# A change to a kernel

A Trainium2 kernel in Tile. Each change is traced through the code before it is run; then its result is given, and at the end why.

## The inputs

From the reference program:

~~~python
D_MODEL = 2048
BATCH = 1
SEQ = 512
DEPTH = 2
HEAD_DIM = 128
RET_HEADS = 6
RET_W = RET_HEADS * HEAD_DIM
RET_CHUNK = 128
DIFF_HEADS = 4
DIFF_QK = HEAD_DIM // 2
DIFF_W = DIFF_HEADS * HEAD_DIM
Q_BLOCK = 128
LRU_W = 768
LRU_BLOCKS = 8
LRU_BW = LRU_W // LRU_BLOCKS
CONV_W = 4
LRU_C = 8.0
D_MIX = RET_W + DIFF_W + LRU_W
SPLIT_SIZES = (RET_W, RET_W, RET_W, RET_W,
               DIFF_W, DIFF_W, DIFF_W, DIFF_W,
               LRU_W, LRU_W)
D_IN = sum(SPLIT_SIZES)
ROPE_THETA = 10000.0
EPS = 1e-6
kernel_name = "hybrid_retention_diffattn_rglru_block"
_drawn_inputs = setup_inputs
def setup_inputs(seed: int = 0) -> dict:
    key = jax.random.key(seed)
    ks = jax.random.split(key, 20)
    f32 = jnp.float32
    x = jax.random.normal(ks[0], (BATCH, SEQ, D_MODEL), f32)
    positions = jnp.broadcast_to(jnp.arange(SEQ, dtype=jnp.int32), (BATCH, SEQ))
    pre_norm_g = 1.0 + 0.05 * jax.random.normal(ks[1], (DEPTH, D_MODEL), f32)
    w_in = jax.random.normal(ks[2], (DEPTH, D_MODEL, D_IN), f32) * (D_MODEL ** -0.5)
    diff_lambda_q1 = 0.1 * jax.random.normal(ks[3], (DEPTH, DIFF_QK), f32)
    diff_lambda_k1 = 0.1 * jax.random.normal(ks[4], (DEPTH, DIFF_QK), f32)
    diff_lambda_q2 = 0.1 * jax.random.normal(ks[5], (DEPTH, DIFF_QK), f32)
    diff_lambda_k2 = 0.1 * jax.random.normal(ks[6], (DEPTH, DIFF_QK), f32)
    diff_subln_g = 1.0 + 0.05 * jax.random.normal(ks[7], (DEPTH, HEAD_DIM), f32)
    lru_conv_w = jax.random.normal(ks[8], (DEPTH, CONV_W, LRU_W), f32) * (CONV_W ** -0.5)
    lru_conv_b = 0.01 * jax.random.normal(ks[9], (DEPTH, LRU_W), f32)
    lru_wa = jax.random.normal(ks[10], (DEPTH, LRU_BLOCKS, LRU_BW, LRU_BW), f32) * (LRU_BW ** -0.5)
    lru_ba = 0.01 * jax.random.normal(ks[11], (DEPTH, LRU_W), f32)
    lru_wx = jax.random.normal(ks[12], (DEPTH, LRU_BLOCKS, LRU_BW, LRU_BW), f32) * (LRU_BW ** -0.5)
    lru_bx = 0.01 * jax.random.normal(ks[13], (DEPTH, LRU_W), f32)
    u = jax.random.uniform(ks[14], (DEPTH, LRU_W), f32, minval=0.9, maxval=0.999)
    s = u ** (1.0 / LRU_C)
    lru_lambda = jnp.log(s) - jnp.log1p(-s)
    w_out = jax.random.normal(ks[15], (DEPTH, D_MIX, D_MODEL), f32) * (D_MIX ** -0.5)
    post_norm_g = 1.0 + 0.05 * jax.random.normal(ks[16], (DEPTH, D_MODEL), f32)
    return {"x": x, "positions": positions, "pre_norm_g": pre_norm_g, "w_in": w_in,
            "diff_lambda_q1": diff_lambda_q1, "diff_lambda_k1": diff_lambda_k1,
            "diff_lambda_q2": diff_lambda_q2, "diff_lambda_k2": diff_lambda_k2,
            "diff_subln_g": diff_subln_g, "lru_conv_w": lru_conv_w, "lru_conv_b": lru_conv_b,
            "lru_wa": lru_wa, "lru_ba": lru_ba, "lru_wx": lru_wx, "lru_bx": lru_bx,
            "lru_lambda": lru_lambda, "w_out": w_out, "post_norm_g": post_norm_g}
def setup_inputs(seed=0):
    import zlib
    import numpy as np
    out = dict(_drawn_inputs(seed))
    spreads = {}
    factors = {'lru_ba': 49.682, 'lru_bx': 29.224}
    for name, (base, spread) in spreads.items():
        noise = np.random.default_rng([zlib.crc32(name.encode()), seed]).standard_normal(out[name].shape)
        drawn = base * np.exp(spread * noise) if base else spread * noise
        out[name] = __import__('jax').numpy.asarray(drawn.astype(out[name].dtype))
    for name, factor in factors.items():
        out[name] = (out[name] * factor).astype(out[name].dtype)
    return out
~~~

## The kernel

This version passes the check below. Parts that the changes do not touch are left out, as marked.

~~~python
import math
from collections import deque
from itertools import chain
from contextlib import ExitStack
from fractions import Fraction
import numpy as np
import concourse.bass as bass
import concourse.tile as tile
from concourse import mybir
from concourse._compat import with_exitstack
F32 = mybir.dt.float32
F32R = mybir.dt.float32r
# ... lines 13 to 16 left out
AX = mybir.AxisListType
PSUM = bass.MemoryType.PSUM
DRAM = bass.MemoryType.DRAM
P = 128
DM = 2048
S = 512
DEPTH = 2
NK = DM // P
NT = S // P
D_MIX = 2048
RET_H = 6
DIFF_H = 4
LRU_W = 768
# ... lines 30 to 44 stand in the diff
_INV_RET = [
    1065353216, 1063071321, 1061099790, 1059396409, 1057924709, 1056341746, 1054144565, 1052246229,
    1050606087, 1049189025, 1047353397, 1045237791, 1043409929, 1041830679, 1040466226, 1038387316,
# ... lines 48 to 60 left out
def _pieces(scale, bits, count):
    rest = Fraction(62831853071795864769252867665590057683943387987502, 10 ** 49) * scale
    unit = Fraction(2) ** int(rest).bit_length()
    out = []
    for _ in range(count):
        unit /= 2 ** bits
        q = rest // unit * unit
        rest -= q
# ... lines 69 to 77 stand in the diff
    V, A, G, T = nc.vector, nc.scalar, nc.gpsimd, nc.tensor
    ctx.enter_context(tc.manual_schedule(engines={mybir.EngineType.SP}))
    const = ctx.enter_context(tc.tile_pool(name="const", bufs=1))
    up = ctx.enter_context(tc.tile_pool(name="up", bufs=NU))
    wp = ctx.enter_context(tc.tile_pool(name="wp", bufs=WBUFS))
    tp = ctx.enter_context(tc.tile_pool(name="tp", bufs=8))
    pb = ctx.enter_context(tc.tile_pool(name="pb", bufs=4, space=PSUM))
    pm = ctx.enter_context(tc.tile_pool(name="pm", bufs=3, space=PSUM))
    pa = ctx.enter_context(tc.tile_pool(name="pa", bufs=1, space=PSUM))
    dp = ctx.enter_context(tc.tile_pool(name="dp", bufs=1, space=DRAM))
    uid = [0]
    def nm(s):
        uid[0] += 1
        return f"{s}_{uid[0]}"
    def U(s, dt=F32):
        return up.tile([P, S], dt, tag="u", name=nm(s))
    def tiny(s, n):
        t = tp.tile([P, 32], F32, tag="tiny", name=nm(s))
        return t[:, :n]
    def SM(s):
        return pm.tile([P, S], F32, tag="sm", name=nm(s))
# ... lines 99 to 104 stand in the diff
    mret = cmt[:, CM_RET:CM_RET + P]
    pp = []
    for l in range(DEPTH):
        pp.append(const.tile([P, PP_N], F32, name=f"pp{l}"))
    nc.scalar.dma_start(pp[0], ppar[0])
    mhalf = const.tile([P, 8], F32, name="mhalf")
    G.memset(mhalf, -0.5)
# ... lines 112 to 139 stand in the diff
        for _ in range(n):
            for g in list(side)[:1]:
                try:
                    next(g)
                except StopIteration:
                    side.remove(g)
# ... lines 146 to 192 stand in the diff
    sin_d = const.tile([P, S], F32, name="sin_d")
    magic = 12582912.0
    def tables():
        pi_ = U("posi", I32)
        nc.sync.dma_start(pi_, pos.rearrange("b s -> (b s)").partition_broadcast(P))
        nc.sync.dma_start(cpt, cp)
        nc.sync.dma_start(pp[1], ppar[1])
# ... lines 200 to 255 left out
    ssy = const.tile([P, NT, 4], F32, name="ssy")
    msy = const.tile([P, NT], F32, name="msy")
    rstd = const.tile([P, NT], F32, name="rstd")
    junk = const.tile([P, S], F32, name="junk")
    lamneg = const.tile([P, DEPTH], F32, name="lamneg")
    lruc = const.tile([P, DEPTH, LRU_T], F32, name="lruc")
    subg = const.tile([P, DEPTH], F32, name="subg")
# ... lines 263 to 266 left out
    def layer_params(l):
        lam_init = 0.8 - 0.6 * math.exp(-0.3 * l)
        lq = U("lq")
        nc.sync.dma_start(lq[:, :256], lamqk[l].partition_broadcast(P))
        d = tiny("dots", 2)
        for j in range(2):
            V.tensor_tensor(lq[:, 256 + 64 * j:320 + 64 * j], lq[:, 128 * j:128 * j + 64],
                            lq[:, 128 * j + 64:128 * j + 128], op=ALU.mult)
            V.tensor_reduce(d[:, j:j + 1], lq[:, 256 + 64 * j:320 + 64 * j], op=ALU.add, axis=AX.X)
        yield
        two = tiny("two", 8)
        V.memset(two, 2.0)
        log2e = 1.4426950408889634
        V.tensor_scalar(d, d, log2e, None, op0=ALU.mult)
        e = tiny("e", 2)
        G.tensor_tensor(e, two[:, :2], d, op=ALU.pow)
        yield
        V.tensor_tensor(lamneg[:, l:l + 1], e[:, 1:2], e[:, 0:1], op=ALU.subtract)
        V.tensor_scalar(lamneg[:, l:l + 1], lamneg[:, l:l + 1], -lam_init, None, op0=ALU.add)
        V.tensor_scalar(subg[:, l:l + 1], pp[l][:, PP_SUB:PP_SUB + 1], 1.0 - lam_init, None, op0=ALU.mult)
        lam = pp[l][:, PP_LAM:PP_LAM + LRU_T]
        na = tiny("na", LRU_T)
        V.tensor_scalar(na, lam, -1.0, None, op0=ALU.mult)
        V.tensor_tensor(na, na, lam, op=ALU.min)
        V.tensor_scalar(na, na, log2e, None, op0=ALU.mult)
        u = tiny("u", LRU_T)
        G.tensor_tensor(u, two[:, :LRU_T], na, op=ALU.pow)
        yield
        den = tiny("den", LRU_T)
        V.tensor_scalar(den, u, 2.0, None, op0=ALU.add)
        V.reciprocal(den, den)
        V.tensor_tensor(u, u, den, op=ALU.mult)
        s2 = tiny("s2", LRU_T)
        V.tensor_tensor(s2, u, u, op=ALU.mult)
        acc = tiny("acc", LRU_T)
        V.tensor_scalar(acc, s2, 1.0 / 19, 1.0 / 17, op0=ALU.mult, op1=ALU.add)
        for n in (15, 13, 11, 9, 7, 5, 3, 1):
            V.tensor_tensor(acc, acc, s2, op=ALU.mult)
            V.tensor_scalar(acc, acc, 1.0 / n, None, op0=ALU.add)
        V.tensor_tensor(acc, acc, u, op=ALU.mult)
        mn = tiny("mn", LRU_T)
        V.tensor_scalar(mn, lam, 0.0, None, op0=ALU.min)
        V.scalar_tensor_tensor(acc, acc, -2.0, mn, op0=ALU.mult, op1=ALU.add)
        V.tensor_scalar(lruc[:, l, :], acc, 8.0, None, op0=ALU.mult)
        yield
    def layer_rstd(st):
        ss = tiny("ss", NT)
        V.tensor_reduce(ss, ssx, op=ALU.add, axis=AX.X)
        rsqrt_mean(rstd, ss, DM, NT)
        yield
        ps = SM("rsb")
        for tb in range(NT):
# ... lines 319 to 325 left out
    def lead(n):
        for _ in range(n):
            yield
    def ready():
        prepared[0] = True
        yield
# ... lines 332 to 334 left out
    def rope(st, raw, dst, key, kind):
        yield from wait_ready()
# ... lines 337 to 345 left out
        (G if kind == 'ret' else V).tensor_tensor(raw, raw, t2, op=ALU.add)
# ... lines 347 to 351 left out
    def stack(st, nat, h, kind):
        lo_, hi_ = slice(0, 64), slice(64, 128)
# ... lines 354 to 372 left out
    def evac_rope(st, ps, dst, key, kind):
        raw = U("qk")
        V.tensor_tensor(raw, ps, st["rsb"], op=ALU.mult)
        side.append(rope(st, raw, dst, key, kind))
    def diff_attention(l, st):
        dv = st["dv"]
        st["dod"] = {}
        units = [(i, h) for i in range(NT) for h in range(DIFF_H)]
        s0s, s1s, wts, accs, pws = {}, {}, {}, {}, {}
        def stage_a(i, h):
# ... lines 383 to 401 left out
            for c, sums in ((0, s0s[i]), (1, s1s[i])):
                p = U("pr")
                A.activation(p[:, :n], sc[c][:, :n], AF.Exp, bias=mx[:, c:c + 1], scale=0.125,
                             accum_out=sums[:, h:h + 1])
# ... lines 406 to 411 left out
        def stage_b(i, h):
# ... lines 413 to 417 left out
            wt = U("wT")
            A.copy(wt[:, :n], ps[:, :n])
            wts[i, h] = wt
        def stage_c(i, h):
            if h == 0:
                accs[i] = pa.tile([P, S], F32, tag="acc", name=nm("acc"))
            wt = wts.pop((i, h))
# ... lines 425 to 427 left out
            if h == DIFF_H - 1:
# ... lines 429 to 432 left out
                ss = tiny("dss", 4)
# ... lines 434 to 444 left out
        for n in range(len(units) + 2):
            if n < len(units):
                stage_a(*units[n])
            if 0 <= n - 1 < len(units):
                stage_b(*units[n - 1])
            if 0 <= n - 2 < len(units):
                stage_c(*units[n - 2])
# ... lines 452 to 463 stand in the diff
        return s
    def evac_dg(st):
        def f(tb, ps):
            s = silu_gate(ps, tb, S, "dgs")
            V.scalar_tensor_tensor(s, ps, rstd[:, tb:tb + 1], s, op0=ALU.mult, op1=ALU.mult)
            st["dg"][tb] = s
        return f
    def diff_final(l, st):
        for tb in range(NT):
            V.tensor_tensor(st["dod"][tb], st["dod"][tb], st["dg"][tb], op=ALU.mult)
        yield
        for h in range(DIFF_H):
# ... lines 476 to 485 stand in the diff
        wts = []
        for g in range(2):
            raw, hi, lo = U("gwr"), U("gwh", F32R), U("gwl", F32R)
            nw = 4 * BW
            nc.sync.dma_start(raw[:BW, :nw], gw[l, hf, g])
            A.copy(hi[:BW, :nw], raw[:BW, :nw])
            V.tensor_tensor(lo[:BW, :nw], raw[:BW, :nw], hi[:BW, :nw], op=ALU.subtract)
            wts.append((hi, lo))
# ... lines 494 to 496 left out
        for j in range(3):
            t = 3 * hf + j
            lx = st["lx"][t]
# ... lines 500 to 508 left out
            lo = U("xl", F32R)
# ... lines 510 to 515 left out
        for g in range(2):
            wh, wl = wts[g]
            for b in range(4):
                ps = SM("gate")
                cols = slice(b * BW, (b + 1) * BW)
# ... lines 521 to 554 left out
    def evac_lx(st, ps, t):
        o = U("lx")
        V.tensor_tensor(o, ps, st["rsb"], op=ALU.mult)
        st["lx"][t] = o
    def evac_lg(st, ps, t):
        o = U("lg")
        V.tensor_tensor(o, ps, st["rsb"], op=ALU.mult)
        s = U("lgs")
# ... lines 563 to 579 stand in the diff
                     start=True, stop=True)
        pk = SM("rk")
        for n in range(NT - 1):
            T.transpose(pk[:, n * P:(n + 1) * P], k[:, n * P:(n + 1) * P], ident)
        sT = U("sT")
        V.scalar_tensor_tensor(sT.rearrange("p (n i) -> p n i", n=NT), ps.rearrange("p (n i) -> p n i", n=NT),
                               cpt[:, CP_KW + h:CP_KW + h + 1], mret[:, None, :].to_broadcast([P, NT, P]),
                               op0=ALU.mult, op1=ALU.mult)
        kn = U("kn")
        A.activation(kn[:, :384], pk[:, :384], AF.Identity, scale=cpt[:, CP_KD + h:CP_KD + h + 1])
# ... lines 590 to 609 left out
        A.activation(sq, po, AF.Square)
        ss = tiny("rss", 4)
        V.tensor_reduce(ss, sq.rearrange("p (n e) -> p n e", n=NT), op=ALU.add, axis=AX.X)
        V.tensor_scalar(ss, ss, cpt[:, CP_G2 + h:CP_G2 + h + 1], EPS, op0=ALU.mult, op1=ALU.add)
        f = tiny("rf", 4)
        G.tensor_tensor(f, ss, mhalf[:, :4], op=ALU.pow)
        V.tensor_scalar(f, f, cpt[:, CP_G1 + h:CP_G1 + h + 1], None, op0=ALU.mult)
        o = U("ro")
# ... lines 618 to 661 stand in the diff
            for n in range(4):
                t = U("xr")
                nc.sync.dma_start(t, src[tb * P:(tb + 1) * P, n * S:(n + 1) * S])
                st["xr"][tb, n] = t
                if n % 2:
                    yield
    def squares(st, tbs):
        for t in tbs:
            for q in range(4):
# ... lines 671 to 700 stand in the diff
        rs, y, xr = st["ry"][tb], st["y"][tb, n], st["xr"].pop((tb, n))
        if last and n == 3:
            A.activation(y, y, AF.Identity, scale=rs)
            G.tensor_tensor(y, y, xr, op=ALU.add)
        else:
            V.scalar_tensor_tensor(y, y, rs, xr, op0=ALU.mult, op1=ALU.add)
# ... lines 707 to 746 stand in the diff
                i = base + b
                if i < 6:
                    evac_lx(st, ps, i)
                else:
# ... lines 751 to 784 stand in the diff
        xts[k] = U("xT")
        nc.sync.dma_start(xts[k], xt[k * P:(k + 1) * P, :])
    def start_h(k):
        hi, lo = U("hhi", F32R), U("hlo", F32R)
        g = pp[0][:, PP_G + k:PP_G + k + 1]
# ... lines 790 to 795 stand in the diff
        for k in range(NK):
            j = int(k % NPOOL == 1)
            sq = U("xsq")
            A.activation(sq, xts[k], AF.Square)
            if j in acc:
                (V, G)[j].tensor_tensor(acc[j], acc[j], sq, op=ALU.add)
            else:
                acc[j] = sq
            if k % 2:
                yield
        ps = SM("ssx")
        for tb in range(NT):
            for j in range(2):
                T.matmul(ps[:, tb:tb + 1], lhsT=acc[j][:, tb * P:(tb + 1) * P], rhs=ones,
                         start=(j == 0), stop=(j == 1))
        V.tensor_copy(ssx[:, :, 0], ps[:, :NT])
        V.memset(ssx[:, :, 1:], 0.0)
        yield from layer_rstd(st)
# ... lines 814 to 816 left out
    for n in range(NWARM):
        T.matmul(wps, lhsT=warm[:, :P], rhs=warm, start=(n == 0), stop=(n == NWARM - 1))
    V.tensor_copy(junk[:, :1], wps[:, :1])
    for k in range(NK):
        if k % 2 == 0 and k // 2 in XLEAD:
            ensure(XLEAD[k // 2])
        if k > 1:
            load_xt(k)
        start_h(k)
# ... lines 826 to 844 stand in the diff
    f32 = np.float32
    idx = np.arange(P, dtype=np.float64)
    lg = np.log1p(-np.power(2.0, -5.0 - np.arange(RET_H)))
    cp = np.zeros((P, CP_N), f32)
    cp[:64, CP_INV] = np.array(_INV_RET, np.uint32).view(f32)
    cp[64:96, CP_INV] = np.array(_INV_DIFF, np.uint32).view(f32)
    cp[96:128, CP_INV] = np.array(_INV_DIFF, np.uint32).view(f32)
    cp[:, CP_SGN] = np.where(np.arange(P) >= 96, -1.0, 1.0)
# ... lines 853 to 863 left out
def _lru_order():
    order = []
    for hf in range(2):
# ... lines 867 to 870 left out
def _param_block(inp, lru):
    f32 = np.float32
    pp = np.zeros((DEPTH, P, PP_N), f32)
# ... lines 874 to 876 left out
    for col, name in ((PP_CB, "lru_conv_b"), (PP_BA, "lru_ba"), (PP_BX, "lru_bx"), (PP_LAM, "lru_lambda")):
        v = np.asarray(inp[name])[:, lru]
        pp[:, :, col:col + LRU_T] = v.reshape(DEPTH, LRU_T, P).transpose(0, 2, 1)
    pp[:, :, PP_SUB] = np.asarray(inp["diff_subln_g"])
    for g, name in enumerate(("lru_ba", "lru_bx")):
        for hf in range(2):
            pp[:, :BW, PP_SB + 2 * g + hf] = np.asarray(inp[name])[:, (4 * hf + 3) * BW:(4 * hf + 4) * BW]
    return pp
def _gate_blocks(inp):
# ... lines 886 to 891 stand in the diff
    return w.transpose(0, 4, 1, 3, 2, 5).reshape(d, c // S, r // (2 * P), P, 2 * S)
def kernel(**inputs):
    import concourse.bacc as _bacc
    from concourse.bass_utils import run_bass_kernel_spmd as _run
    cp, cm = _constants()
# ... lines 897 to 904 stand in the diff
        "in_xt": x[0].T,
        "in_pos": np.asarray(inputs["positions"]),
        "in_ppar": _param_block(inputs, lru),
        "in_lamqk": lam,
        "in_w_in": _chunks(w_in[:, :, cols]),
        "in_gw": _gate_blocks(inputs),
        "in_w_out": _chunks(w_out[:, rows, :]),
        "in_postg": np.asarray(inputs["post_norm_g"]),
# ... lines 913 to 917 left out
    args = [nc.dram_tensor(k, v.shape, mybir.dt.from_np(v.dtype), kind="ExternalInput").ap()
            for k, v in arrays.items()]
    args.append(nc.dram_tensor("out_0", (1, S, DM), F32, kind="ExternalOutput").ap())
# ... lines 921 to 924 left out
~~~

## The check

Each version is built for the chip and then run in the instruction-level simulator with its race detector on. The run must end, and the outputs must be finite and agree with the reference within bounds. A version can fail by a data race, a semaphore race, a deadlock, NaN or inf, wrong values, a read of memory that it has not written, or a refusal by the build. The simulator fills memory that was never written with NaN and refuses most reads of bytes that still belong to an earlier tile. Tile gives a tile its slot at its first write; tiles of one tag take their slots in the order in which the code first writes them, while other ready work may be reordered; a deadlock over slots is found when the kernel is built. The race detector takes semaphore waits and drains, with what follows from them, as order. Queue order serves between TensorE's matmuls and transposes, except in the row-tile case below; on another engine it does not order a compute instruction's write after an earlier compute instruction's read, whatever the distance. It also counts as data races, when nothing orders them, two engines on one PSUM bank and 32-partition quadrant, reads included; two matmuls from different row tiles of one tiling mode into one bank and quadrant; and two Pool instructions in which different Q7 cores both read or both write the same 16 partitions, the cores being counted from each operand's start partition. A wait on an engine's compute instruction covers its earlier compute instructions. Most reads of SBUF or PSUM bytes last written under another tensor's name are refused, padding included.

## Change 1, to the kernel above

~~~diff
--- before.py
+++ after.py
@@ -30,15 +30,16 @@
 LRU_T = LRU_W // P
 BW = 96
 EPS = 1e-6
-NU = 77
+NU = 75
 WBUFS = 3
+RBUFS = 4
 NWARM = 9
 NPOOL = 4
 LEAD, SLEAD, RLEAD = 4, 8, 6
-DEFER = 3
 HP = 300
 XLEAD = {0: 0, 1: 1, 2: 2, 4: 3, 5: 4, 6: 5}
-C_RQ, C_RV, C_RG, C_DQ, C_DK, C_DV, C_DG, C_LX = 0, 1536, 2304, 3072, 3584, 4096, 4608, 5120
+(G_DV, G_V, G_G, G_VG, G_DQ, G_DK, G_LX, G_LX1, G_LX2, G_R0, G_R1, G_R2, G_DG) = range(13)
+K_LRU, K_RET, K_DIFF = (0, 1, 8, 9, 2, 3), (10, 11, 4, 5, 12, 13), (6, 7, 14, 15)
 PP_G, PP_CW, PP_CB, PP_BA, PP_BX, PP_LAM, PP_SUB, PP_SB, PP_N = 0, 16, 40, 46, 52, 58, 64, 65, 69
 CP_INV, CP_SGN, CP_KW, CP_KD, CP_G1, CP_G2, CP_N = 0, 1, 2, 8, 14, 20, 26
 CM_ID, CM_RET, CM_DIFF, CM_N = 0, 128, 256, 768
@@ -69,9 +70,17 @@
         out.append(float(q))
     return out
 class Pass:
-    def __init__(self, form, wsrc, kts, banks, act, evac, defer=False):
-        self.form, self.wsrc, self.kts = form, wsrc, kts
-        self.banks, self.act, self.evac, self.defer = banks, act, evac, defer
+    def __init__(self, form, wsrc, act, evac):
+        self.form, self.wsrc, self.act, self.evac = form, wsrc, act, evac
+class Pair:
+    def __init__(self, w1, w2, act, sums, out1, out2):
+        self.w, self.act, self.sums, self.out = (w1, w2), act, sums, (out1, out2)
+        self.x, self.b22 = {}, {}
+A11_B11, A12_B21, S1_T1, S2_T2, S4_B22, S3_T3, A22_T4 = range(7)
+SUM_OF = {S1_T1: 0, S2_T2: 1, S4_B22: 3, S3_T3: 2}
+UNITS = ([(A11_B11, c) for c in range(4)] + [(A12_B21, c) for c in range(4)] + [(S1_T1, c) for c in range(4)]
+         + [(s, c) for c in range(4) for s in (S2_T2, S4_B22)]
+         + [(S3_T3, c) for c in range(4)] + [(A22_T4, c) for c in range(4)])
 @with_exitstack
 def tile_hybrid_trunk(ctx, tc, x, xt, pos, ppar, lamqk, w_in, gw, w_out, postg, cp, cm, out):
     nc = tc.nc
@@ -99,6 +108,9 @@
     x2 = x.rearrange("b s d -> (b s) d")
     out2 = out.rearrange("b s d -> (b s) d")
     xs = dp.tile([S, DM], F32, name="xs")
+    sums_in = [dp.tile([4, 4, 2, P, S], F32, name=f"sums_in{l}") for l in range(DEPTH)]
+    sums_out = [dp.tile([4, 4, 2, P, S], F32, name=f"sums_out{l}") for l in range(DEPTH)]
+    vg = [dp.tile([S, 3 * S], F32, name=f"vg{l}") for l in range(DEPTH)]
     cmt = const.tile([P, CM_N], F32, name="cmt")
     cpt = const.tile([P, CP_N], F32, name="cpt")
     ident = cmt[:, CM_ID:CM_ID + P]
@@ -112,28 +124,73 @@
     ones = const.tile([P, 1], F32, name="ones")
     G.memset(ones, 1.0)
     A.activation(ones, ones, AF.Identity)
-    passes = []
-    chunk_list = []
-    chunk_tiles = {}
+    units = []
+    unit_tiles = {}
     loaded = [0]
     last_copy = [None]
-    def load_chunk(i):
-        p, c = chunk_list[i]
-        raw = wp.tile([P, 2, S], F32, tag="raw", name=nm("raw"))
-        hi = wp.tile([P, 2, S], F32R, tag="whi", name=nm("whi"))
-        lo = wp.tile([P, 2, S], F32R, tag="wlo", name=nm("wlo"))
-        src = p.wsrc[c].rearrange("p (k c) -> p k c", k=2)
-        for a, b in (((0, 1), (1, 2)) if i == 0 else ((0, 2),)):
-            if i == 0:
-                load_xt(a)
-            nc.sync.dma_start(raw[:, a:b, :], src[:, a:b, :])
-            last_copy[0] = A.copy(hi[:, a:b, :], raw[:, a:b, :])
-            V.tensor_tensor(lo[:, a:b, :], raw[:, a:b, :], hi[:, a:b, :], op=ALU.subtract)
-        chunk_tiles[i] = (hi, lo)
+    def load_raw(src):
+        raw = wp.tile([P, 2, S], F32, tag="raw", name=nm("raw"), bufs=RBUFS)
+        nc.sync.dma_start(raw, src.rearrange("p (k c) -> p k c", k=2))
+        return raw
+    def split_tiles():
+        return (wp.tile([P, 2, S], F32R, tag="whi", name=nm("whi")),
+                wp.tile([P, 2, S], F32R, tag="wlo", name=nm("wlo")))
+    def split(hi, lo, raw):
+        last_copy[0] = A.copy(hi, raw)
+        V.tensor_tensor(lo, raw, hi, op=ALU.subtract)
+    def load_first(p):
+        src = p.wsrc[0].rearrange("p (k c) -> p k c", k=2)
+        raw = wp.tile([P, 2, S], F32, tag="raw", name=nm("raw"), bufs=RBUFS)
+        hi, lo = split_tiles()
+        for a in range(2):
+            load_xt(a)
+            nc.sync.dma_start(raw[:, a:a + 1, :], src[:, a:a + 1, :])
+            split(hi[:, a:a + 1, :], lo[:, a:a + 1, :], raw[:, a:a + 1, :])
+        return hi, lo
+    def load_pair_unit(p, s, c):
+        w1, w2 = p.w
+        sums = None
+        if s in SUM_OF:
+            sums = U("sh", F32R), U("sl", F32R)
+            assert (SUM_OF[s], c) in p.sums.written
+            for part in range(2):
+                nc.sync.dma_start(sums[part].bitcast(F32), p.sums.dram[SUM_OF[s], c, part])
+        hi, lo = split_tiles()
+        if s in (A11_B11, S1_T1, S2_T2, A22_T4):
+            if s == A11_B11:
+                p.x[c] = [U("wx"), U("wx")]
+                for kk in range(2):
+                    nc.sync.dma_start(p.x[c][kk], w1[c][:, kk * S:(kk + 1) * S])
+            else:
+                raw = load_raw(w2[c] if s == S1_T1 else w2[c + 4] if s == S2_T2 else w1[c + 4])
+                if s == S2_T2:
+                    p.b22[c] = raw
+                for kk in range(2):
+                    G.tensor_tensor(p.x[c][kk], p.x[c][kk], raw[:, kk, :], op=ALU.add)
+            for kk in range(2):
+                split(hi[:, kk, :], lo[:, kk, :], p.x[c][kk])
+            if s == A22_T4:
+                del p.x[c]
+        elif s == S3_T3:
+            raw, more = load_raw(w2[c]), load_raw(w2[c + 4])
+            G.tensor_tensor(raw, raw, more, op=ALU.add)
+            split(hi, lo, raw)
+        else:
+            split(hi, lo, p.b22.pop(c) if s == S4_B22 else load_raw(w1[c + 4]))
+        return hi, lo, sums
     def ensure(i):
-        while loaded[0] <= min(i, len(chunk_list) - 1):
+        while loaded[0] <= min(i, len(units) - 1):
+            n = loaded[0]
+            p, u = units[n]
             with tc.high_priority(HP):
-                load_chunk(loaded[0])
+                if isinstance(p, Pair):
+                    unit_tiles[n] = load_pair_unit(p, *u)
+                elif n == 0:
+                    unit_tiles[n] = load_first(p)
+                else:
+                    hi, lo = split_tiles()
+                    split(hi, lo, load_raw(p.wsrc[u]))
+                    unit_tiles[n] = hi, lo
             loaded[0] += 1
     side = deque()
     def pump(n=1):
@@ -146,47 +203,133 @@
     def drain():
         while side:
             pump()
-    cbase = [0]
+    ubase = [0]
     def run_pass(p):
-        nb = len(p.banks)
-        ps = {b: pb.tile([P, S], F32, tag="big", name=nm("big")) for b in p.banks}
-        nch = len(p.kts) // 2
-        base = cbase[0]
-        cbase[0] += nch
-        cnt = {b: 0 for b in p.banks}
-        total = len(p.kts) * 3
+        ps = {b: pb.tile([P, S], F32, tag="big", name=nm("big")) for b in range(4)}
+        base = ubase[0]
+        ubase[0] += 8
         def mm(c, b):
-            hi, lo = chunk_tiles[base + c]
+            hi, lo = unit_tiles[base + c]
             for kk in range(2):
-                ah, al = p.act[p.kts[2 * c + kk]]
-                for wt, at in ((hi, ah), (hi, al), (lo, ah)):
+                ah, al = p.act[2 * c + kk]
+                for n, (wt, at) in enumerate(((hi, ah), (hi, al), (lo, ah))):
                     if p.form == "A":
                         lhsT, rhs = wt[:, kk, b * P:(b + 1) * P], at
                     else:
                         lhsT, rhs = at[:, b * P:(b + 1) * P], wt[:, kk, :]
-                    T.matmul(ps[b], lhsT=lhsT, rhs=rhs, start=(cnt[b] == 0), stop=(cnt[b] == total - 1))
-                    cnt[b] += 1
-            if cnt[b] == total:
+                    T.matmul(ps[b], lhsT=lhsT, rhs=rhs, start=(c == kk == n == 0), stop=(c == 7 and kk == 1 and n == 2))
+            if c == 7:
                 with tc.high_priority(HP):
                     p.evac(b, ps[b])
-        order = []
-        rest = 0
-        if p.defer:
-            order += [(c, b) for c in range(DEFER) for b in p.banks[:2]]
-            order += [(c, b) for b in p.banks[2:] for c in range(DEFER)]
-            rest = DEFER
-        tail = nch - (2 if nb == 4 else 3)
-        for c in range(rest, tail):
-            order += [(c, b) for b in p.banks]
-        for b in p.banks:
-            order += [(c, b) for c in range(tail, nch)]
+        order = [(c, b) for c in range(6) for b in range(4)]
+        order += [(c, b) for b in range(4) for c in (6, 7)]
         for n, (c, b) in enumerate(order):
-            ensure(base + max(c, n // nb) + 2)
+            ensure(base + max(c, n // 4) + 2)
             mm(c, b)
             if n % 2 == 1:
                 pump()
-        for c in range(nch):
-            del chunk_tiles[base + c]
+        for c in range(8):
+            del unit_tiles[base + c]
+    def run_pair(p):
+        base = ubase[0]
+        ubase[0] += len(UNITS)
+        ps, c1, c5 = {}, {}, {}
+        lo_, hi_ = slice(0, 256), slice(256, 512)
+        def stationary(s, c, kk, part, sums):
+            if s in SUM_OF:
+                return sums[part][:, kk * 256:(kk + 1) * 256]
+            k = 2 * c + kk + (0 if s == A11_B11 else 8)
+            return p.act[k][part][:, hi_ if s == A22_T4 else lo_]
+        def evac(s, t, x):
+            o1, o2 = p.out
+            if s == A11_B11:
+                c1[t] = U("c1")
+                A.copy(c1[t], x)
+            elif s == A12_B21:
+                e = U("e")
+                V.tensor_tensor(e, x, c1[t], op=ALU.add)
+                o1(t, e)
+            elif s == S1_T1:
+                c5[t] = U("c5")
+                A.copy(c5[t], x)
+            elif s == S2_T2:
+                V.tensor_tensor(c1[t], x, c1[t], op=ALU.subtract)
+                V.tensor_tensor(c5[t], c5[t], c1[t], op=ALU.add)
+            elif s == S4_B22:
+                e = U("e")
+                V.tensor_tensor(e, x, c5[t], op=ALU.add)
+                o2(t, e)
+            elif s == S3_T3:
+                V.tensor_tensor(c5[t], c5[t], x, op=ALU.subtract)
+                V.tensor_tensor(c1[t], x, c1[t], op=ALU.subtract)
+                o2(2 + t, c5.pop(t))
+            else:
+                V.tensor_tensor(c1[t], x, c1[t], op=ALU.add)
+                o1(2 + t, c1.pop(t))
+        for n, (s, c) in enumerate(UNITS):
+            ensure(base + n + 3)
+            hi, lo, sums = unit_tiles.pop(base + n)
+            for t in range(2):
+                if c == 0:
+                    ps[s, t] = pb.tile([P, S], F32, tag="big", name=nm("big"))
+                for kk in range(2):
+                    ah, al = (stationary(s, c, kk, part, sums)[:, t * P:(t + 1) * P] for part in range(2))
+                    for m, (wt, at) in enumerate(((hi, ah), (hi, al), (lo, ah))):
+                        T.matmul(ps[s, t], lhsT=at, rhs=wt[:, kk, :], start=(c == kk == m == 0),
+                                 stop=(c == 3 and kk == 1 and m == 2))
+                if c == 3:
+                    with tc.high_priority(HP):
+                        evac(s, t, ps.pop((s, t)))
+            pump(2)
+    class Sums:
+        def __init__(self, dram, f):
+            self.dram, self.f, self.made, self.written = dram, f, {}, set()
+        def make(self, c, n, eng):
+            f, made = self.f, self.made
+            t = made[c, n] = U("sf")
+            def minus(dst, a, b):
+                if isinstance(a, tuple):
+                    eng.tensor_tensor(dst, a[0], b, op=ALU.subtract)
+                    eng.tensor_tensor(dst, dst, a[1], op=ALU.add)
+                else:
+                    eng.tensor_tensor(dst, a, b, op=ALU.subtract)
+            for kk in range(2):
+                cols = slice(kk * 256, (kk + 1) * 256)
+                (a11, a21), (a12, a22) = f[2 * c + kk], f[2 * c + kk + 8]
+                if n == 0:
+                    minus(t[:, cols], a21, a22)
+                elif n == 1:
+                    minus(t[:, cols], a11, made[c, 0][:, cols])
+                elif n == 2:
+                    minus(t[:, cols], a11, a21)
+                else:
+                    minus(t[:, cols], a12, made[c, 1][:, cols])
+            hi, lo = U("sfh", F32R), U("sfl", F32R)
+            A.copy(hi, t)
+            eng.tensor_tensor(lo, t, hi, op=ALU.subtract)
+            for part, x in enumerate((hi, lo)):
+                nc.gpsimd.dma_start(self.dram[n, c, part], x.bitcast(F32))
+            self.written.add((n, c))
+            if n == 3:
+                del made[c, 0], made[c, 1], made[c, 3]
+            if n == 2:
+                del made[c, 2]
+                for k in (2 * c, 2 * c + 1, 2 * c + 8, 2 * c + 9):
+                    del f[k]
+        def rest(self, eng):
+            for c in range(4):
+                for n in (1, 3):
+                    self.make(c, n, eng)
+                    yield
+            for c in range(4):
+                self.make(c, 2, eng)
+                yield
+        def chunk(self, c, eng):
+            for n in (0, 1, 3, 2):
+                self.make(c, n, eng)
+                yield
+    def halves(x):
+        return x[:, :256], x[:, 256:]
     cos_r = const.tile([P, S], F32, name="cos_r")
     sin_r = const.tile([P, S], F32, name="sin_r")
     cos_d = const.tile([P, S], F32, name="cos_d")
@@ -452,12 +595,34 @@
             yield
             if units[min(n, 15)][0] >= 2:
                 yield
-    def evac_dv(st):
-        def f(tb, ps):
-            t = U("dv")
-            A.activation(t, ps, AF.Identity, scale=rstd[:, tb:tb + 1])
-            st["dv"][tb] = t
+    def out_dv(st):
+        def f(tb, e):
+            def task():
+                A.activation(e, e, AF.Identity, scale=rstd[:, tb:tb + 1])
+                st["dv"][tb] = e
+                yield
+            side.append(task())
         return f
+    def out_vg(l, block, gate0):
+        def f(tb, e):
+            def task():
+                r = rstd[:, tb:tb + 1]
+                if gate0:
+                    V.tensor_scalar(e[:, :gate0], e[:, :gate0], r, None, op0=ALU.mult)
+                if gate0 < S:
+                    s = U("rgs")
+                    A.activation(s[:, gate0:], e[:, gate0:], AF.Sigmoid, scale=r)
+                    V.scalar_tensor_tensor(e[:, gate0:], e[:, gate0:], r, s[:, gate0:], op0=ALU.mult, op1=ALU.mult)
+                nc.gpsimd.dma_start(vg[l][tb * P:(tb + 1) * P, block * S:(block + 1) * S], e)
+                yield
+            side.append(task())
+        return f
+    def load_vg(l, h, gate):
+        t = U("rvg")
+        col = (gate * S + h * P) if h < 4 else 2 * S + gate * 256 + (h - 4) * P
+        nc.sync.dma_start(t.rearrange("p (n e) -> p n e", n=NT),
+                          vg[l].rearrange("(n p) c -> p n c", p=P)[:, :, col:col + P])
+        return t
     def silu_gate(ps, tb, width, name):
         s = U(name)
         A.activation(s[:, :width], ps, AF.Sigmoid, scale=rstd[:, tb:tb + 1])
@@ -476,10 +641,9 @@
             ps = SM("dT")
             for tb in range(NT):
                 T.transpose(ps[:, tb * P:(tb + 1) * P], st["dod"][tb][:, h * P:(h + 1) * P], ident)
-            hi, lo = U("mhi", F32R), U("mlo", F32R)
-            A.activation(hi, ps, AF.Identity, scale=subg[:, l:l + 1])
-            V.scalar_tensor_tensor(lo, ps, subg[:, l:l + 1], hi, op0=ALU.mult, op1=ALU.subtract)
-            st["mix"][6 + h] = (hi, lo)
+            m = U("mf")
+            A.activation(m, ps, AF.Identity, scale=subg[:, l:l + 1])
+            mixed(l, st, K_DIFF[h], m)
             yield
     def lru_half(l, st, hf):
         pr = pp[l]
@@ -563,17 +727,16 @@
         A.activation(s, o, AF.Sigmoid)
         G.tensor_tensor(s, s, o, op=ALU.mult)
         st["lg"][t] = s
-    def lru_final(st):
+    def lru_final(l, st):
         for t in range(LRU_T):
             m = st["lh"][t]
             V.tensor_tensor(m, m, st["lg"][t], op=ALU.mult)
-            hi, lo = U("mhi", F32R), U("mlo", F32R)
-            A.copy(hi, m)
-            V.tensor_tensor(lo, m, hi, op=ALU.subtract)
-            st["mix"][10 + t] = (hi, lo)
+            mixed(l, st, K_LRU[t], m)
             yield
     def ret_head(l, st, h):
-        q, k, v = st["rq"][h], st["rk"][h], st["rv"][h]
+        v = load_vg(l, h, 0)
+        yield
+        q, k = st["rq"][h], st["rk"][h]
         ps = SM("rs")
         for n in range(NT):
             T.matmul(ps[:, n * P:(n + 1) * P], lhsT=k[:, n * P:(n + 1) * P], rhs=q[:, n * P:(n + 1) * P],
@@ -618,44 +781,33 @@
         V.tensor_tensor(o.rearrange("p (n e) -> p n e", n=NT), po.rearrange("p (n e) -> p n e", n=NT),
                         f[:, :, None].to_broadcast([P, NT, P]), op=ALU.mult)
         st["ro"][h] = o
-        del st["rq"][h], st["rk"][h], st["rv"][h]
+        del st["rq"][h], st["rk"][h]
         yield
     def ret_all(l, st, heads):
         for h in heads:
             yield from ret_head(l, st, h)
-    def ret_final(st, heads):
+    def ret_final(l, st, heads):
         for h in heads:
+            g = load_vg(l, h, 1)
+            yield
             o = st["ro"].pop(h)
-            G.tensor_tensor(o, o, st["rg"][h], op=ALU.mult)
+            G.tensor_tensor(o, o, g, op=ALU.mult)
             ps = SM("rT")
             for tb in range(NT):
                 T.transpose(ps[:, tb * P:(tb + 1) * P], o[:, tb * P:(tb + 1) * P], ident)
-            hi, lo = U("mhi", F32R), U("mlo", F32R)
-            A.copy(hi, ps)
-            V.tensor_tensor(lo, ps, hi, op=ALU.subtract)
-            st["mix"][h] = (hi, lo)
+            m = U("mf")
+            A.copy(m, ps)
+            mixed(l, st, K_RET[h], m)
             yield
-    def evac_rvg(st, items):
-        def f(tb, ps):
-            gl = [j for j, (kind, h) in enumerate(items) if kind == "g"]
-            if gl:
-                g0, g1 = gl[0] * P, (gl[-1] + 1) * P
-                s = silu_gate(ps[:, g0:g1], tb, g1 - g0, "rgs")
-            for j, (kind, h) in enumerate(items):
-                d = st["rv" if kind == "v" else "rg"]
-                if h not in d:
-                    d[h] = U("r" + kind)
-                dst = d[h][:, tb * P:(tb + 1) * P]
-                src = ps[:, j * P:(j + 1) * P]
-                if kind == "v":
-                    if j % 2:
-                        A.activation(dst, src, AF.Identity, scale=rstd[:, tb:tb + 1])
-                    else:
-                        V.tensor_scalar(dst, src, rstd[:, tb:tb + 1], None, op0=ALU.mult)
-                else:
-                    V.scalar_tensor_tensor(dst, src, rstd[:, tb:tb + 1], s[:, j * P - g0:(j + 1) * P - g0],
-                                           op0=ALU.mult, op1=ALU.mult)
-        return f
+    def mixed(l, st, k, m):
+        hi, lo = U("mhi", F32R), U("mlo", F32R)
+        A.copy(hi, m)
+        V.tensor_tensor(lo, m, hi, op=ALU.subtract)
+        st["mix"][k] = (hi, lo)
+        st["mf"][k] = halves(m)
+        c = k % 8 // 2
+        if all(n in st["mf"] for n in (2 * c, 2 * c + 1, 2 * c + 8, 2 * c + 9)):
+            side.appendleft(st["sums_out"].chunk(c, G))
     def load_x(l, st):
         src = x2 if l == 0 else xs
         for tb in range(NT):
@@ -671,30 +823,36 @@
                 A.activation(junk, st["y"][t, q], AF.Square, accum_out=ssx[:, t, q:q + 1])
                 if q % 2:
                     yield
-    def evac_y(l, st, n):
-        def f(tb, ps):
-            y = U("y")
-            A.activation(junk, ps, AF.Square, accum_out=ssy[:, tb, n:n + 1])
+    def out_y(l, st, n):
+        def f(tb, y):
+            A.activation(junk, y, AF.Square, accum_out=ssy[:, tb, n:n + 1])
             st["y"][tb, n] = y
-            if n == 3:
+            here = [m for m in range(4) if (tb, m) in st["y"]]
+            if len(here) == 4:
                 ms = tiny("sy", 1)
-                V.scalar_tensor_tensor(ms, ssy[:, tb, 3:4], 1.0 / DM, msy[:, tb:tb + 1], op0=ALU.mult, op1=ALU.add)
+                V.scalar_tensor_tensor(ms, ssy[:, tb, n:n + 1], 1.0 / DM, msy[:, tb:tb + 1], op0=ALU.mult, op1=ALU.add)
                 st["ry"][tb] = tiny("ry", 1)
                 G.tensor_tensor(st["ry"][tb], ms, mhalf[:, :1], op=ALU.pow)
-            V.tensor_tensor(y, ps, st["pg"][n], op=ALU.mult)
-            if n == 2:
+            V.tensor_tensor(y, y, st["pg"][n], op=ALU.mult)
+            if len(here) == 3:
                 ss = tiny("sy", 1)
-                V.tensor_reduce(ss, ssy[:, tb, :3], op=ALU.add, axis=AX.X)
+                V.tensor_tensor(ss, ssy[:, tb, 0:1], ssy[:, tb, 1:2], op=ALU.add)
+                V.tensor_tensor(ss, ss, ssy[:, tb, n:n + 1], op=ALU.add)
                 V.tensor_scalar(msy[:, tb:tb + 1], ss, 1.0 / DM, EPS, op0=ALU.mult, op1=ALU.add)
-            if n == 3 and l == DEPTH - 1:
+            if len(here) == 4 and l == DEPTH - 1:
                 for q in range(4):
                     finish(l, st, tb, q)
-            elif n == 3:
-                if tb % 2:
-                    for q in range(4):
-                        for t in (tb - 1, tb):
-                            finish(l, st, t, q)
-                    side.append(squares(st, (tb - 1, tb)))
+            elif len(here) == 4 and tb % 2:
+                for q in (0, 2, 1, 3):
+                    for t in (tb - 1, tb):
+                        finish(l, st, t, q)
+                    turn(l, st, tb // 2, q)
+                if tb == 3:
+                    nx = st["next"]["sums_in"]
+                    for c in range(4):
+                        nx.make(c, 0, V)
+                    side.append(nx.rest(G))
+                side.append(squares(st, (tb - 1, tb)))
         return f
     def finish(l, st, tb, n):
         last = l == DEPTH - 1
@@ -707,40 +865,48 @@
         dst = out2 if last else xs
         eng = nc.sync if last and tb >= 2 else nc.gpsimd
         eng.dma_start(dst[tb * P:(tb + 1) * P, n * S:(n + 1) * S], y)
-        if not last:
-            hn = st["next"]["h"]
+    def turn(l, st, half, n):
+        hn, fn = st["next"]["h"], st["next"]["f"]
+        cols = slice(half * 256, half * 256 + 256)
+        for jj in range(2):
             ps = SM("hT")
-            for j in range(4):
-                T.transpose(ps[:, j * P:(j + 1) * P], y[:, j * P:(j + 1) * P], ident)
-            for j in range(4):
-                k = 4 * n + j
+            for j in range(2):
+                for i in range(2):
+                    y = st["y"][2 * half + i, n]
+                    T.transpose(ps[:, j * 256 + i * P:j * 256 + (i + 1) * P],
+                                y[:, (2 * jj + j) * P:(2 * jj + j + 1) * P], ident)
+            fb = U("hf") if half else None
+            for j in range(2):
+                k = 4 * n + 2 * jj + j
                 if k not in hn:
                     hn[k] = (U("hhi", F32R), U("hlo", F32R))
-                hi, lo = (t[:, tb * P:(tb + 1) * P] for t in hn[k])
+                hi, lo = (t[:, cols] for t in hn[k])
                 g = pp[l + 1][:, PP_G + k:PP_G + k + 1]
-                A.activation(hi, ps[:, j * P:(j + 1) * P], AF.Identity, scale=g)
-                V.scalar_tensor_tensor(lo, ps[:, j * P:(j + 1) * P], g, hi, op0=ALU.mult, op1=ALU.subtract)
+                src = ps[:, j * 256:(j + 1) * 256]
+                if half:
+                    f = fb[:, j * 256:(j + 1) * 256]
+                    A.activation(f, src, AF.Identity, scale=g)
+                    fn[k] = (tuple(t[:, :256].bitcast(F32) for t in hn[k]), f)
+                A.activation(hi, src, AF.Identity, scale=g)
+                V.scalar_tensor_tensor(lo, src, g, hi, op0=ALU.mult, op1=ALU.subtract)
     def new_state():
         return {k: {} for k in ("h", "dq", "dk", "dqs", "dks", "dv", "dg", "lx", "lg", "lh", "rq", "rk", "rv", "rg", "ro",
-                                "mix", "y", "ry", "xr", "pg")}
+                                "mix", "y", "ry", "xr", "pg", "f", "mf")}
     states = [new_state() for _ in range(DEPTH)]
+    for l in range(DEPTH):
+        states[l]["sums_in"] = Sums(sums_in[l], states[l]["f"])
+        states[l]["sums_out"] = Sums(sums_out[l], states[l]["mf"])
     for l in range(DEPTH - 1):
         states[l]["next"] = states[l + 1]
-    allk = list(range(NK))
-    outk = list(range(10, 16)) + list(range(0, 10))
     layer_passes = []
     for l in range(DEPTH):
         st = states[l]
         W = w_in[l]
-        tbs = list(range(NT))
-        def A_(c0, evac):
-            return Pass("A", W[c0 // S], allk, tbs, st["h"], evac)
-        def B_(c0, evac, defer=False):
-            return Pass("B", W[c0 // S], allk, tbs, st["h"], evac, defer)
-        def ev_rq(st, base):
+        def A_(g, evac):
+            return Pass("A", W[g], st["h"], evac)
+        def ev_r(st, p):
             def f(b, ps):
-                i = base + b
-                evac_rope(st, ps, st["rq"] if i < 6 else st["rk"], i % 6, "ret")
+                evac_rope(st, ps, st["rk"] if b % 2 else st["rq"], 2 * p + b // 2, "ret")
             return f
         def ev_l(st, base):
             def f(b, ps):
@@ -751,34 +917,30 @@
                     evac_lg(st, ps, i - 6)
             return f
         seq = [
-            (B_(C_DV, evac_dv(st), l > 0), []),
-            (A_(C_DQ, lambda b, ps, st=st: evac_rope(st, ps, st["dq"], b, "dq")), []),
-            (A_(C_DK, lambda b, ps, st=st: evac_rope(st, ps, st["dk"], b, "dk")),
+            (A_(G_DQ, lambda b, ps, st=st: evac_rope(st, ps, st["dq"], b, "dq")), []),
+            (Pair(W[G_DV], W[G_V], st["h"], st["sums_in"], out_dv(st), out_vg(l, 0, S)), []),
+            (Pair(W[G_G], W[G_VG], st["h"], st["sums_in"], out_vg(l, 1, 0), out_vg(l, 2, 256)), []),
+            (A_(G_DK, lambda b, ps, st=st: evac_rope(st, ps, st["dk"], b, "dk")),
              [lambda st=st, l=l: diff_attention(l, st)]),
-            (A_(C_LX, ev_l(st, 0)), [lambda st=st, l=l: lru_half(l, st, 0)]),
-            (A_(C_LX + 512, ev_l(st, 4)), [lambda st=st, l=l: lru_half(l, st, 1)]),
-            (A_(C_LX + 1024, ev_l(st, 8)), [lambda st=st: lru_final(st)]),
-            (A_(C_RQ, ev_rq(st, 0)), []),
-            (A_(C_RQ + 512, ev_rq(st, 4)), []),
-            (A_(C_RQ + 1024, ev_rq(st, 8)), []),
-            (B_(C_RV, evac_rvg(st, [("v", 0), ("v", 1), ("v", 2), ("v", 3)])),
-             [lambda st=st, l=l: ret_all(l, st, range(4))]),
-            (B_(C_RV + 512, evac_rvg(st, [("v", 4), ("v", 5), ("g", 0), ("g", 1)])),
-             [lambda st=st, l=l: ret_all(l, st, (4, 5))]),
-            (B_(C_RV + 1024, evac_rvg(st, [("g", 2), ("g", 3), ("g", 4), ("g", 5)])),
-             [lambda st=st: ret_final(st, range(6))]),
-            (B_(C_DG, evac_dg(st)), [lambda st=st, l=l: diff_final(l, st)]),
+            (A_(G_LX, ev_l(st, 0)), [lambda st=st, l=l: lru_half(l, st, 0)]),
+            (A_(G_LX1, ev_l(st, 4)), [lambda st=st, l=l: lru_half(l, st, 1)]),
+            (A_(G_LX2, ev_l(st, 8)), [lambda st=st, l=l: lru_final(l, st)]),
+            (A_(G_R0, ev_r(st, 0)), [lambda st=st, l=l: ret_all(l, st, (0, 1))]),
+            (A_(G_R1, ev_r(st, 1)), [lambda st=st, l=l: ret_all(l, st, (2, 3)),
+                                     lambda st=st, l=l: ret_final(l, st, (0, 1))]),
+            (A_(G_R2, ev_r(st, 2)), [lambda st=st, l=l: ret_all(l, st, (4, 5)),
+                                     lambda st=st, l=l: ret_final(l, st, range(2, 6))]),
+            (Pass("B", W[G_DG], st["h"], evac_dg(st)), [lambda st=st, l=l: diff_final(l, st)]),
         ]
+        if l:
+            seq[0:3] = seq[1:3] + seq[0:1]
         WO = w_out[l]
-        for n in range(4):
-            groups = [tbs] if n < 3 else [[0, 1], [2, 3]]
-            for g in groups:
-                seq.append((Pass("B", WO[n], outk, g, st["mix"], evac_y(l, st, n)), []))
+        for n in (0, 2):
+            seq.append((Pair(WO[n], WO[n + 1], st["mix"], st["sums_out"], out_y(l, st, n), out_y(l, st, n + 1)), []))
         layer_passes.append(seq)
         for p, _ in seq:
-            passes.append(p)
-            for c in range(len(p.kts) // 2):
-                chunk_list.append((p, c))
+            for u in (UNITS if isinstance(p, Pair) else range(8)):
+                units.append((p, u))
     st = states[0]
     xts = {}
     def load_xt(k):
@@ -790,6 +952,14 @@
         A.activation(hi, xts[k], AF.Identity, scale=g)
         V.scalar_tensor_tensor(lo, xts[k], g, hi, op0=ALU.mult, op1=ALU.subtract)
         st["h"][k] = (hi, lo)
+    def start_sums():
+        for c in range(4):
+            for k in (2 * c, 2 * c + 1, 2 * c + 8, 2 * c + 9):
+                G.tensor_scalar(xts[k], xts[k], pp[0][:, PP_G + k:PP_G + k + 1], None, op0=ALU.mult)
+                st["f"][k] = halves(xts.pop(k))
+            st["sums_in"].make(c, 0, G)
+            yield
+        yield from st["sums_in"].rest(G)
     def start_norm():
         nc.sync.dma_start(cmt, cm)
         acc = {}
@@ -826,19 +996,18 @@
     for l in range(DEPTH):
         st = states[l]
         if l == 0:
-            side.append(chain(start_norm(), lead(LEAD), tables(), layer_params(0), layer_params(1), ready()))
+            side.append(chain(start_norm(), start_sums(), tables(), layer_params(0), layer_params(1), ready()))
         else:
             side.append(chain(lead(RLEAD), layer_rstd(st)))
         for i, (p, tasks) in enumerate(layer_passes[l]):
-            if i == 13:
+            if i >= 11:
                 drain()
-            if i in (13, 14, 15, 16):
-                n = i - 13
-                st["pg"][n] = U("pg")
-                nc.sync.dma_start(st["pg"][n], postg[l, n * S:(n + 1) * S].partition_broadcast(P))
-            if i == 15:
+                for n in (2 * i - 22, 2 * i - 21):
+                    st["pg"][n] = U("pg")
+                    nc.sync.dma_start(st["pg"][n], postg[l, n * S:(n + 1) * S].partition_broadcast(P))
+            if i == 12:
                 side.append(load_x(l, st))
-            run_pass(p)
+            (run_pair if isinstance(p, Pair) else run_pass)(p)
             for t in tasks:
                 side.append(t())
 def _constants():
@@ -886,6 +1055,19 @@
     w = np.stack([np.asarray(inp["lru_wa"]), np.asarray(inp["lru_wx"])], axis=1)
     w = w.reshape(DEPTH, 2, 2, 4, BW, BW)
     return w.transpose(0, 2, 1, 4, 3, 5).reshape(DEPTH, 2, 2, BW, 4 * BW)
+def _columns(lru):
+    rq, rk, rv, rg, dq, dk, dv, dg, lx, lg = np.split(
+        np.arange(6656), np.cumsum([768, 768, 768, 768, 512, 512, 512, 512, 768]))
+    head = [(rq[h * P:(h + 1) * P], rk[h * P:(h + 1) * P]) for h in range(RET_H)]
+    return np.concatenate([dv, rv[:S], rg[:S], rv[S:], rg[S:], dq, dk, lx[lru], lg[lru],
+                           *[x for qk in head for x in qk], dg])
+def _rows(lru):
+    tiles = {}
+    for t, k in enumerate(K_LRU):
+        tiles[k] = D_MIX - LRU_W + lru[t * P:(t + 1) * P]
+    for h, k in enumerate(K_RET + K_DIFF):
+        tiles[k] = np.arange(h * P, (h + 1) * P)
+    return np.concatenate([tiles[k] for k in range(NK)])
 def _chunks(w):
     d, r, c = w.shape
     w = w.reshape(d, r // (2 * P), 2, P, c // S, S)
@@ -897,8 +1079,7 @@
     lru = _lru_order()
     x = np.asarray(inputs["x"])
     w_in, w_out = np.asarray(inputs["w_in"]), np.asarray(inputs["w_out"])
-    cols = np.concatenate([np.arange(C_LX), C_LX + lru, C_LX + LRU_W + lru])
-    rows = np.concatenate([D_MIX - LRU_W + lru, np.arange(D_MIX - LRU_W)])
+    cols, rows = _columns(lru), _rows(lru)
     lam = np.concatenate([np.asarray(inputs[f"diff_lambda_{n}"]) for n in ("q1", "k1", "q2", "k2")], axis=1)
     arrays = {
         "in_x": x,
~~~

### Trace

1. Hunks, in order.
- Constants: `NU` 77→75, `RBUFS = 4`, new column and row order.
- `Pair`, `UNITS`: 28 units per pair (7 products, 4 chunks each).
- DRAM tiles `sums_in`, `sums_out`, `vg`.
- Loaders: tags `raw` (4 slots), `whi`/`wlo` (3 each), `u` tiles `wx`, `sh`, `sl`.
- `run_pass` cut to four banks; `run_pair` uses `big` banks and `u` tiles `c1`, `c5`, `e`.
- `Sums` uses `sf`, `sfh`, `sfl`, with stores on the Pool queue.
- `out_dv`, `out_vg`, `load_vg`, `mixed`, `out_y` and `turn` replace the old evacuations.
- The pass list has 11 input entries, then output pairs at i = 11 and 12. Host permutations `_columns`, `_rows`.

2. Space. `u` goes from 77·2 KiB = 154 to 75·2 = 150. `wp` goes from 3·12 = 36 to 4·4 + 3·4 + 3·4 = 40. Both totals are 190 KiB per partition. PSUM stays 4 + 3 + 1 = 8 banks.

3. Is the seven-product algebra right? Weights: x = B11, then +B12, +B22, +B21; T3 = B12 + B22. Sums: s0 = A21−A22, s1 = A11−s0, s2 = A11−A21, s3 = A12−s1.
- Flipping the signs of B12, B21, A12 and A22 gives Winograd's form, with s1 = −S2, s3 = −S4, and products −M5, −M6, −M3, M7, −M4.
- `c1 = x - c1` gives −U2. `c5 + c1` gives −U4. `x + c5` gives C12.
- `c5 - x` gives C22. `x - c1` gives U3. `x + c1` gives C21. All four blocks agree.

4. Host order. `_columns` lays out dv, v, g, the v/g tail, dq, dk, 1536 of lx/lg, 1536 of rq/rk, then dg: blocks 0 to 12, as the enum has it. `K_LRU + K_RET + K_DIFF` covers 0..15 once. `load_vg` at h = 5 with the gate gives 1024+256+128, inside block 2's gate half. These match.

5. Is a sum read before it is made? Layer 0: unit 8 is ensured at n = 5, after 16 + 10 = 26 pumps; `start_norm` takes 8 yields, then the rstd steps, then four `make(c, 0)`. The body of `layer_rstd` is partly left out. Layer 1: `make(c, 0, V)` runs inside `out_y`, and `rest(G)` is queued ahead of the rstd chain. Output sums: `drain()` at i = 11, after which `units` has reached only sum-free units. The assert holds on the printed lines.

6. Tuple operands: `fn[k]` is ((hi, lo), f), and only a11 and a12 are tuples. In `make` these are always the minuend `a`, so `isinstance(a, tuple)` covers them. New Pool operands are all SBUF.

7. PSUM: S2 and S4 interleave and hold 2 + 2 `big` banks. S3 takes S2's two after `evac`, which allocates no `u` tile for S2. This closes.

8. Slots of tag `u` at the start of layer 0: `h` 32, `xts` 16, `sf` 4, `wx` 8, dq raws 4, `c1` 2, and about 3 in transit, near 69. `make(c, 2)` then drops `f`. Below 75 on what is printed; the temporaries of `tables` are left out.

9. Slots in layer 0's second output pair (i = 12). `load_x` has read all 16 `xr` within the first few units. At n = 19 (S4, c = 3) `ensure(base + n + 3)` has loaded units 20, 21 and 22, the S3 chunks 0 to 2. Then `evac` for t = 1 calls `o2(1, e)`: `len(here) == 4 and tb % 2` is true, and four `finish`/`turn` rounds run with half 0. `hn[k] = (U("hhi", F32R), U("hlo", F32R))` for 16 values of k takes 32 new `u` tiles in mid-pair. Is there room, counting only what cannot be freed without a later allocation?

10. Held at that point:
- `mix` k = 8..15, hi and lo: 16. `A22_T4` still reads `p.act[k]` for these; k = 0..7 ended with `A11_B11`.
- `y` of tb 2, 3 with n = 0, 1, from the first pair: 4.
- `xr` of tb 2, 3: 8, popped only by their `finish`.
- `c1` 2 and `c5` 2, held for S3 and A22.
- `p.x`: 8, deleted only at `if s == A22_T4`.
- `pg[2]`, `pg[3]`: 2.
- `hn`: 32.

Sum: 16+4+8+4+8+2+32 = 74. The eight `y` of tb 0, 1 are not counted: `squares` can read them without a new `u` tile. The six prefetched S3 sums are not counted either: units 20 to 22 can run and free them. So the 32 `hn` tiles fit in 75.

11. The next `u` tiles in code order come at n = 20: `ensure(base + 23)` loads S3, c = 3, with `sums = U("sh", F32R), U("sl", F32R)`. These need 74 + 2 = 76 slots. `sh` takes the 75th; `sl` has none.

12. Can anything held be freed first?
- `c5` passes on as `y` and is not released, and S3's `evac` needs the c = 3 matmuls, which read `sl`.
- `xr`, `pg` and the old `y` need tb 2, 3 to finish, behind S3 and A22.
- `hn` belongs to the next layer.
- `mix` and `p.x` need units 24 to 27. Each needs `load_raw(w1[c + 4])`, a `nc.sync.dma_start` coded after the one that fills `sl`. With `manual_schedule(engines={mybir.EngineType.SP})` the SP queue is not reordered, so those loads stand behind the blocked DMA.

The ring closes: `sl` waits for a slot, the slot for an A22 unit, the A22 unit's load for `sl`'s DMA.

13. Did the old code avoid this? Its last group `[2, 3]` needed only `wp` chunks to free all of `mix` behind the `hn` writes, with no load into a `u` tile between. The new pair puts sum loads from `u` there, with two slots fewer. If SP could be reordered, A22's loads could pass and free `p.x`; that is the main doubt.

14. Remaining places. `turn` half 1: `hn` 32, `hf` 8, `sf` 4, prefetched `wx` 6, well below 75. The DRAM writes and reads of `vg` and the sums go through Tile's own tiles, which Tile tracks. Whether the builder accepts a DMA into a float32r tile through `bitcast(F32)` the Trainium skill does not say; it only says that a float32r destination would otherwise cast.

15. Weighing: arithmetic, layouts and banks hold. The one fault found is the slot count in layer 0's last pair, 76 wanted against `NU = 75` with the releasing loads later on the same ordered queue. That would be found when the kernel is built, ahead of any value comparison. The forecast is a deadlock over slots, with doubt because the margin is a single slot.

Verdict before the run: it deadlocks (chance of passing: 35 in 100).

### Result

The version deadlocked.

~~~text
DeadlockException: Deadlock detected!
Tile sl_1531_7188 (needed by I-7190, InstDMACopy from kernel.py::157) is waiting for a slot of tag 'u' of pool 'up' (bufs=75); all of that tag's slots are held by c1_1231_5896, c1_1232_5904, c1_1387_6616, c1_1388_6624, c5_1276_6106, c5_1277_6114, c5_1438_6842, c5_1439_6850, hhi_1491_7072, hhi_1493_7076, hhi_1496_7085, hhi_1498_7089, hhi_1501_7102, hhi_1503_7106, hhi_1506_7115, hhi_1508_7119, hhi_1511_7132, hhi_1513_7136, hhi_1516_7145, hhi_1518_7149, hhi_1521_7162, hhi_1523_7166, hhi_1526_7175, hhi_1528_7179, hlo_1492_7073, hlo_1494_7077, hlo_1497_7086, hlo_1499_7090, hlo_1502_7103, hlo_1504_7 [cut]
If the tiles on a line above must be live at the same time, raise bufs= for their tag or give some of them another tag.
  line 1102, in kernel: with tile.TileContext(nc) as tc:
~~~

## Trying a fix

Steps 9 to 12 found this: `sl_1531_7188` is the S3, c = 3 tile that step 11 leaves without a slot. The four `c1` and four `c5` and the printed `hhi`/`hlo` match step 10; the rest is cut. Needed are 76 against bufs=75.

~~~diff
--- before.py
+++ after.py
@@ -31,7 +31,7 @@
 BW = 96
 EPS = 1e-6
-NU = 75
+NU = 77
 WBUFS = 3
-RBUFS = 4
+RBUFS = 3
 NWARM = 9
 NPOOL = 4
~~~

With 77 slots `sh` and `sl` fit beside the 74 held, one to spare; S3 then ends and A22's loads free `p.x` and `mix`. Dropping a `raw` slot pays: 154 + 36 is again 190 KiB. At most one `raw` waits in `b22` between adjacent units, and S3 wants two, so three suffice. Layer 1's last pair makes no `hn`. Faults hidden so far, in races over the sums or in values, remain the main risk. Chance of passing: 83 in 100.

The patched version passed the check.

The run confirms that with 77 slots of tag `u` and three `raw` slots the ring no longer forms in the build, and that no fault hid behind it in the check. The patched version was not run on a chip. The patch cures the fault for the check and gives up the change's fourth `raw` slot and its cut of `NU`. No run tested either line alone, so whether `NU = 77` needs `RBUFS = 3` for space is not proven. Another place that might be mended is `load_x`, which holds the `xr` tiles of tb 2 and 3 long before `finish` uses them.

## Why change 1 failed

Tile gives slots of one tag in the order of first writes, and `manual_schedule` keeps the SP queue in code order. So an SP load that waits for a slot must not stand ahead of the loads through which that slot would come free. Before the change the weight chunks came from `wp` alone, so no load of the last output group took a `u` slot behind the `hn` writes, and all of `mix` could go. The change put the S3 sum loads from `u` there and kept `p.x` alive until A22.

On a chip. The build stops while the instructions are being ordered, so no program exists and nothing reaches a chip.

The trace in hindsight. Steps 9 to 12 decided it, and their counts hold. The message's alphabetical list goes from `c5` straight to `hhi` with no `e` tile, so leaving out the `y` tiles of tb 0, 1 was right. The result settles step 13's doubt: the A22 loads did not pass the blocked SP DMA. Step 11's demand of 76 fits the pass of the patched version with 77 slots. That version keeps the `bitcast(F32)` loads, so its pass settles step 14's question for the build and simulator. Steps 5 and 8 rested partly on left-out lines.

To carry over. When a change puts loads that take slots of a shared tag on an in-order queue, count at each such load the tiles of that tag that are still held. Leave out those that can be freed without the load, anything behind it on that queue or a later allocation of that tag. If the rest and the load's own tiles are more than `bufs`, the build deadlocks; if they fit, a release that depends on a later DMA of that queue does not block that load.
